# A change to a kernel

A Trainium2 kernel in raw Bass. Each change is traced through the code before it is run; then its result is given, and at the end why.

## The inputs

From the reference program:

~~~python
D_MODEL = 1024
BATCH = 1
SEQ = 256
DEPTH = 2
N_MIXERS = 2
CONV_CHANNELS = D_MODEL
CONV_WIDTH = 31
HEAD_DIM = 64
HEADS_PER_GROUP = 4
DILATION_PAIRS = ((128, 1), (512, 4), (2048, 16))
N_GROUPS = len(DILATION_PAIRS)
N_HEADS = N_GROUPS * HEADS_PER_GROUP
D_ATTN = N_HEADS * HEAD_DIM
N_BUCKETS = 32
REL_MAX_DISTANCE = 2048
D_FF = -(-8 * D_MODEL // (3 * 256)) * 256
EPS = 1e-6
N_CONV_LAYERS = (DEPTH + 1) // 2
N_ATTN_LAYERS = DEPTH // 2
NEG_INF = -1e30
N_EVEN = (DEPTH + 1) // 2
N_ODD = DEPTH // 2
A_HEADS = D_MODEL // (4 * HEAD_DIM)
B_HEADS = D_MODEL // (2 * HEAD_DIM)
IDX_HEADS = 8
IDX_DIM = 64
TOPK_MAX = 256
C_HEADS = D_MODEL // HEAD_DIM
C_KV_HEADS = C_HEADS // 4
WINDOW = 128
FFN_HIDDEN = ((8 * D_MODEL // 3 + 255) // 256) * 256
Q_BLOCK = 128
NORM_EPS = 1e-6
EVEN_COLS = sum(EVEN_SIZES)
ODD_SIZES = (C_HEADS * HEAD_DIM, C_KV_HEADS * HEAD_DIM, C_KV_HEADS * HEAD_DIM)
ODD_COLS = sum(ODD_SIZES)
_drawn_inputs = setup_inputs
def setup_inputs(seed=0):
    out = dict(first_inputs(seed))
    for name, value in second_inputs(seed + 1).items():
        if name != "x":
            out[name + "_2"] = value
    return out
def setup_inputs(seed=0):
    import zlib
    import numpy as np
    out = dict(_drawn_inputs(seed))
    spreads = {}
    factors = {'conv_b_pw1': 4.965,
     'conv_b_dw': 2.94,
     'conv_ln_b': 5.83,
     'conv_b_pw2': 3.888,
     'norm_mix_2': 3.503,
     'norm_ffn_2': 7.197,
     'qn_a_2': 8.0,
     'kn_a_2': 8.0,
     'lam_q1_2': 4.285,
     'lam_k1_2': 3.817,
     'lam_q2_2': 8.0,
     'lam_k2_2': 8.0,
     'subln_a_2': 8.0,
     'qn_b_2': 8.0,
     'kn_b_2': 8.0,
     'qn_c_2': 106.715,
     'kn_c_2': 150.932,
     'sinks_c_2': 200.0}
    for name, (base, spread) in spreads.items():
        noise = np.random.default_rng([zlib.crc32(name.encode()), seed]).standard_normal(out[name].shape)
        drawn = base * np.exp(spread * noise) if base else spread * noise
        out[name] = __import__('jax').numpy.asarray(drawn.astype(out[name].dtype))
    for name, factor in factors.items():
        out[name] = (out[name] * factor).astype(out[name].dtype)
    return out
~~~

## The kernel

This version passes the check below. Parts that the changes do not touch are left out, as marked.

~~~python
from contextlib import ExitStack
import numpy as np
import concourse.bass as bass
from concourse import mybir
F32 = mybir.dt.float32
F32R = mybir.dt.float32r
ALU = mybir.AluOpType
ACT = mybir.ActivationFunctionType
AX = mybir.AxisListType
P = 128
T = 256
D = 1024
KD = 8
# ... lines 14 to 17 left out
BLK = 8
# ... lines 19 to 42 left out
class Product:
    def __init__(self, name, tiles, kts, lead=0, order=None, double=(), banks=(0, 1, 2, 3, 4)):
        self.name, self.tiles, self.kts, self.double, self.banks = name, tiles, kts, double, banks
        self.order = tuple(order or range(kts))
        self.lead = lead
        self.seq = ([(n, kt) for kt in self.order for n in range(lead)]
                    + [(m, kt) for n in range(lead, tiles) if n - 1 not in double
                       for kt in self.order for m in ((n, n + 1) if n in double else (n,))])
PRODUCTS = [
    Product("pw1", 16, KD, 4), Product("pw2", 8, KD, 4),
    Product("gu0", 44, KD, 3, banks=(0, 1, 2, 3, 4, 5)), Product("dn0", 8, KF, 3, banks=(0, 1, 2, 3, 4, 5)),
# ... lines 54 to 60 stand in the diff
]
PROD = {p.name: p for p in PRODUCTS}
def number_products():
    block = slot = mm = 0
    bank_slot, unit_mm = {}, {}
    for p in PRODUCTS:
        p.first_slot, p.block, p.slot, p.bank, p.before, p.tile_mm, p.tile_unit = slot, {}, {}, {}, {}, {}, {}
        for nt in range(p.tiles):
            n = 2 if nt in p.double else 0 if nt - 1 in p.double else 1
            p.slot[nt] = tuple(range(slot, slot + n))
            for s in p.slot[nt]:
                p.bank[s] = p.banks[(s - p.first_slot) % len(p.banks)]
                p.before[s] = bank_slot.get(p.bank[s])
                bank_slot[p.bank[s]] = s
            slot += n
        p.slots = slot - p.first_slot
        p.first_block = block
        for nt, kt in p.seq:
# ... lines 79 to 81 left out
        for nt, kt in p.seq:
            if nt - 1 in p.double:
                continue
            b = p.block[nt, kt] + (nt in p.double)
            last = b % BLK == BLK - 1 or b == total - 1
            for s in p.slot[nt]:
                if last or kt == p.order[-1]:
                    mm += 1
                if kt == p.order[-1]:
                    p.tile_mm[s] = mm
            if last:
                unit_mm[b // BLK] = mm
            if kt == p.order[-1]:
                p.tile_unit[nt] = b // BLK
    return block, slot, unit_mm
N_BLOCKS, N_SLOTS, UNIT_MM = number_products()
N_UNITS = -(-N_BLOCKS // BLK)
def first_unit(name):
    return PROD[name].first_block // BLK
def split_to(name, nt):
    return min(PROD[name].tile_unit[nt] + LOOK, N_UNITS - 1)
def low_to(name, nt):
    v = split_to(name, nt)
    return v if v == N_UNITS - 1 else v - 1
def pool_makes(v):
    mixing = any(first_unit(a) + LOOK <= v < first_unit(b) + LOOK for a, b in (("mixe", "oute"), ("mixo", "outo")))
# ... lines 108 to 113 left out
def number_ada():
    steps, n = {}, 0
    for name, first, last, until in (("gu0", "gu0", "mixd", 33), ("gu1", "gu1", "mixe", 66), ("gu2", "gu2", "dn2", 96)):
        a, b = first_unit(first) + LOOK, first_unit(last)
# ... lines 118 to 133 left out
def number_sums():
    at, b = {}, 0
    for name, nt in FFN_SLOTS:
        if b < 6 and ada_done(low_to(name, nt)) >= (b + 1) * 4 * ADA_PARTS:
            at[name, nt] = b
            b += 1
    return at
SUM_AT = number_sums()
# ... lines 142 to 151 stand in the diff
           18: [("top", 6), ("dweigh", 0), ("dfact", 1), ("dscore", 2)],
           19: [("top", 7), ("dnorm", 0), ("dturn", 1), ("dexp", 2)],
           20: [("pick", 0), ("dout", 0), ("dweigh", 1), ("dfact", 2), ("dscore", 3)],
           21: [("dnorm", 1), ("dturn", 2), ("dexp", 3)],
# ... lines 156 to 173 stand in the diff
HH_BEFORE = {1: "pw1", 2: "pw2", 3: "mixd", 4: "outd", 5: "mixe", 6: "oute", 7: "mixo"}
FFN_NORM = (1, 3, 5, 7)
POOL_LOW = (1, 3, 5)
# ... lines 177 to 186 left out
class Tiles:
    def __init__(self, cols_, kind, before=None):
        self.kind = [kind(c) for c in cols_]
        n = dict(before.total) if before else {"query": 0, "key": 0, "value": 0, "plain": 0, "norm": 0, "bank": 0}
# ... lines 191 to 196 left out
            n["norm"] += k in ("query", "key")
            n["bank"] += k != "plain"
        self.total = n
# ... lines 200 to 206 stand in the diff
class Queue:
    def __init__(self, e):
        self.e, self.had, self.n, self.own = e, {}, {}, None
    def wait_ge(self, sem, value):
        if self.had.get(sem.num, 0) < value:
            self.had[sem.num] = value
            self.e.wait_ge(sem, value)
    def then_inc(self, ins, sem, by=1):
        self.n[sem.num] = self.n.get(sem.num, 0) + by
# ... lines 216 to 219 left out
class Signals:
    def __init__(self, new):
# ... lines 222 to 251 left out
        self.etr, self.b6, self.ewe, self.b7 = new("etr"), new("b6"), new("ewe"), new("b7")
        self.dsq, self.dno, self.dln, self.yhh, self.yhl = new("dsq"), new("dno"), new("dln"), new("yhh"), new("yhl")
        self.sk, self.osc, self.om, self.oex, self.ofa = new("sk"), new("osc"), new("om"), new("oex"), new("ofa")
        self.osp, self.otr, self.opt, self.owe, self.ohh, self.ohl = (
            new("osp"), new("otr"), new("opt"), new("owe"), new("ohh"), new("ohl"))
def program(nc, wall, ada, x_in, vec_in, wq_in, row_in, rel_in, k128, kdist, koh, kmask, kbias, scratch, uscr, out):
    with ExitStack() as ctx:
        S = Signals(lambda name: ctx.enter_context(nc.semaphore("s_" + name)))
# ... lines 260 to 265 left out
        HH = [sb(f"HH{i}", [P, KD, T + 2], F32R) for i in range(2)]
        HL = [sb(f"HL{i}", [P, KD, T + 2], F32R) for i in range(2)]
# ... lines 268 to 328 left out
        def mod(l, i, nt):
            c = 48 * l + 8 * i + nt
            return MOD[:, c:c + 1]
# ... lines 332 to 335 left out
        def slot_of(name, nt):
            return PROD[name].slot[nt][-1]
        def end_mm(name):
            return PROD[name].tile_mm[slot_of(name, PROD[name].tiles - 1 - (PROD[name].tiles - 2 in PROD[name].double))]
# ... lines 340 to 353 left out
        def tensor_program():
            pe = Queue(nc.tensor)
            def product(name, hh, hl, width, ready, after=None, before=None):
                p = PROD[name]
                for nt, kt in p.seq:
                    if nt - 1 in p.double:
                        continue
                    if before and nt == 0:
# ... lines 362 to 365 left out
                    last = c1 == BLK or p.block[nt, kt] + two == N_BLOCKS - 1
# ... lines 367 to 370 left out
                    for tt, s in enumerate(p.slot[nt]):
                        if kt == p.order[0] and p.before[s] is not None:
                            pe.wait_ge(S.ev, p.before[s] + 1)
# ... lines 374 to 415 left out
            def convolution():
                def after(nt):
                    if nt == 0:
                        total(0)
                    if nt == 2:
                        pe.wait_ge(S.koh, 16)
                        pe.wait_ge(S.rel, 16)
                        pe.wait_ge(S.sd, 1)
                        pe.then_inc(pe.e.matmul(bank[7][0:12, :], rels[:, :], ohs[:, :], start=True, stop=True), S.relm)
# ... lines 425 to 447 left out
                product("pw2", HH[LN_SET], HL[LN_SET], T, lambda kt: pe.wait_ge(S.lnl, kt + 1))
            def feed_forward(f):
                i = FFN_NORM[f]
                def after(nt):
                    if nt == 0:
                        total(i)
                    sums(f"gu{f}", nt)
                product(f"gu{f}", HH[NORM_SET[i]], HL[NORM_SET[i]], T + 2 if f >= 2 else T, norm_ready(i), after)
                product(f"dn{f}", GH, GL, T, lambda kt: pe.wait_ge(S.gl, KF * f + kt + 1),
# ... lines 457 to 460 left out
            def turn(bk, s):
# ... lines 462 to 464 left out
            def weigh(o, v, pt):
                pe.e.matmul(o, v(0), pt[:, 0:256], start=True, stop=False)
                return pe.e.matmul(o[:, 128:256], v(1), pt[:, 256:384], start=False, stop=True)
            def dilated():
                def step(what, hs):
                    heads = (hs, hs + 4, hs + 8)
                    if what == "score":
                        for g, h in enumerate(heads):
                            n = 3 * hs + g
                            pe.wait_ge(S.ev, max(slot_of("mixd", DILATED.index(h // 2)), slot_of("mixd", DILATED.index(6 + h // 2))) + 1)
                            if n >= 2:
                                pe.wait_ge(S.dmax, 7 * ((n - 2) // 3) + 2 * ((n - 2) % 3) + 2)
                            pe.then_inc(scores(bank[4 + n % 2], aQ[rows64(h), h // 2, :], aK[rows64(h), h // 2, :]), S.dsc)
                    if what == "turn":
                        for g in range(3):
                            n = 3 * hs + g
                            pe.wait_ge(S.dsh, 10 * hs + 4 + 2 * (g + 1))
                            if n >= 2:
                                pe.wait_ge(S.dpt, n - 1)
                            pe.then_inc(turn(bank[6 + n % 2], aS[hs % 2][:, g, :]), S.dtr)
                    if what == "weigh":
                        pe.wait_ge(S.dmax, 28)
                        pe.wait_ge(S.ev, PROD["mixd"].first_slot + PROD["mixd"].slots - (2 if hs < 2 else 0))
                        for g, h in enumerate(heads):
                            pe.wait_ge(S.dpt, 3 * hs + g + 1)
                            if hs:
                                pe.wait_ge(S.dhl, 3 * hs)
                            at = V_AT[h // 2] + h % 2 * 64
                            o = bank[4 + g // 2][rows64(h), g % 2 * T:g % 2 * T + T]
                            pe.then_inc(weigh(o, lambda tt: aV[:, tt, at:at + 64], aP[(3 * hs + g) % 6]), S.dwe)
                def after(nt):
                    if nt == 0:
                        total(2)
                    if nt == 11:
                        pe.wait_ge(S.rst, NORM_RST[2] + 1)
                        pe.wait_ge(S.dpt, 2)
                        for tt in range(2):
                            ins = pe.e.transpose(bank[7][:, tt * P:(tt + 1) * P], RST[NORM_RST[2] % 2][:, tt * P:(tt + 1) * P], ident[:, :])
                        pe.then_inc(ins, S.colt)
                    for w, hs in AFTER_D.get(nt, ()):
                        if w == "turn" and hs == 1:
                            pe.wait_ge(S.colc, 1)
                        step(w, hs)
                def before(kt):
                    for w, hs in BEFORE_D.get(kt, ()):
                        step(w, hs)
                product("mixd", HH[NORM_SET[2]], HL[NORM_SET[2]], T, norm_ready(2), after)
                product("outd", HH[YD_SET], HL[YD_SET], T,
                        lambda kt: pe.wait_ge(S.dhl, 3 * (2 * (kt % 2) + 1) + kt // 2 + 1), None, before)
# ... lines 514 to 532 left out
            def even():
                def score_bank(call):
                    n = AT_HEADS[call]
                    if n < 2:
                        pe.wait_ge(S.ev, PROD["mixe"].first_slot)
# ... lines 538 to 546 left out
                def step(what, k):
# ... lines 548 to 557 left out
                    if what == "sscore":
# ... lines 559 to 562 left out
                    if what == "dturn":
                        pe.wait_ge(*free6(AT_BANK6[what, k, 0]))
                        pe.wait_ge(S.efa, 6 * (k + 1))
                        pe.then_inc(turn(bank[6], eS[k % 2][:, 0, :]), S.etr)
                    if what == "sturn":
                        pe.wait_ge(S.esp, 2 * (k + 1))
                        for g in range(2):
                            pe.wait_ge(*free6(AT_BANK6[what, k, g]))
                            pe.then_inc(turn(bank[6], eS[k % 2][:, g, :]), S.etr)
                    if what == "dweigh":
                        if k:
                            pe.wait_ge(S.b7, k)
                        pe.wait_ge(S.b6, AT_BANK6["dturn", k, 0] + 1)
                        pe.wait_ge(S.b5, TE.bank[TE.col[8 + k]] + 1)
                        pe.then_inc(weigh(bank[7][:, 0:T], lambda tt: eV[:, tt, k * P:(k + 1) * P], eP[k % 5]), S.ewe)
                    if what == "dnorm":
# ... lines 579 to 581 left out
                    if what == "sweigh":
                        pe.wait_ge(S.b7, 4 + k)
                        for g in range(2):
                            pe.wait_ge(S.b6, AT_BANK6["sturn", k, g] + 1)
                            ins = weigh(bank[7][rows64(g), 0:T], lambda tt: eV[:, tt, 512:576], eP[(4 + 2 * k + g) % 5])
                        pe.then_inc(ins, S.ewe)
                def after(s):
                    if s == 0:
                        total(4)
                        pe.wait_ge(S.sqa2, 6)
                        pe.wait_ge(S.amod, 4)
                        pe.e.matmul(bank[6][:, 0:T], ones[:, :], SQC[:, :], start=True, stop=False)
                        pe.wait_ge(S.sq2, 8)
                        pe.then_inc(pe.e.matmul(bank[6][:, 0:T], ones[:, :], SQD[:, :], start=False, stop=True), S.tot2)
                    project(TE, s)
                    if s == 8:
                        pe.wait_ge(S.twb, 1)
# ... lines 599 to 613 stand in the diff
                        query_done(TO, hp)
                        key_done(TO, 8)
                        key_done(TO, 9)
                        for g in range(2):
                            n = 2 * hp + g
                            if n < 2:
                                pe.wait_ge(S.ev, PROD["mixo"].first_slot)
# ... lines 621 to 623 left out
                    if what == "turn":
                        pe.wait_ge(S.osp, 2 * (hp + 1))
                        for g in range(2):
                            if hp or g:
                                pe.wait_ge(S.opt, 2 * hp + g)
                            pe.then_inc(turn(bank[6], oS[hp % 3][:, g, :]), S.otr)
                    if what == "weigh":
                        if hp:
                            pe.wait_ge(S.ohl, hp)
                        pe.wait_ge(S.opt, 2 * hp + 2)
                        pe.wait_ge(S.b5, TO.bank[TO.col[10 + hp // 4]] + 1)
                        for g in range(2):
                            kv = (2 * hp + g) // 4
                            ins = weigh(bank[7][rows64(g), 0:T], lambda tt: oV[:, tt, kv * 64:(kv + 1) * 64], oP[(2 * hp + g) % 6])
                        pe.then_inc(ins, S.owe)
                def after(s):
                    if s == 0:
                        total(6)
                    project(TO, s)
                    if s == 9:
# ... lines 644 to 657 stand in the diff
            feed_forward(1)
            even()
            feed_forward(2)
            odd()
            feed_forward(3)
        def scalar_program():
# ... lines 664 to 674 left out
            def norm_high(i, nt):
# ... lines 676 to 678 left out
                act(HH[NORM_SET[i]][:, nt, 0:T], TN[(8 * i + nt) % 3][:, :], ACT.Copy, S.hh)
# ... lines 680 to 699 left out
            def norm_root(i):
# ... lines 701 to 703 left out
                last = {2: "pw1", 4: "gu0", 5: "mixd", 7: "mixe", 9: "gu2"}.get(k)
                if last:
                    root(k, bank[7][:, 0:T], epsb, S.ev, PROD[last].first_slot + PROD[last].slots)
# ... lines 707 to 722 left out
            def residual(name, i, before=None):
                p = PROD[name]
                for kt in p.order if before else ():
                    before(kt)
                    highs(min(p.block[0, kt] // BLK + LOOK, N_UNITS - 1))
                for nt in range(p.tiles):
                    highs(split_to(name, nt))
                    if i is not None:
                        if nt == 0:
                            warm()
                        norm_high(i, nt)
                        square(i, nt)
                        if i == 4:
                            square2(nt)
                    sums(name, nt)
            def convolution():
# ... lines 739 to 760 left out
                for kt in range(KD):
# ... lines 762 to 764 left out
                    act(HH[LN_SET][:, kt, 0:T], SQ8[:, kt, :], ACT.Copy, S.lnh)
                residual("pw2", 1)
                act(cond[:, :], vec[:, VCOL["c"]:VCOL["c"] + 8], ACT.Silu, S.cond)
            def feed_forward(f):
# ... lines 769 to 786 left out
                residual(f"dn{f}", i + 1 if f < 3 else None)
            def dilated():
                def step(what, hs):
                    heads = (hs, hs + 4, hs + 8)
                    ST = aST[hs % 2]
                    if what == "exp":
                        ac.wait_ge(S.dmax, 7 * hs + 7)
                        for g in range(3):
                            for i, (a, b) in enumerate(QB):
                                act(aS[hs % 2][:, g, a:b], aS[hs % 2][:, g, a:b], ACT.Exp, S.dex, scale=1.0,
                                    bias=ST[:, 1, 2 * g + i:2 * g + i + 1], accum_out=ST[:, 2, 2 * g + i:2 * g + i + 1])
                        ac.settle()
                        act(ST[:, 3, :], ST[:, 2, :], ACT.Ln, S.dex)
                    if what == "log":
                        ac.wait_ge(S.dlog, 5 * hs + 5)
                        act(ST[:, 4, :], ST[:, 4, :], ACT.Exp, S.de1)
                    if what == "turn":
                        for n in range(3 * hs, 3 * hs + 3):
                            ac.wait_ge(S.dtr, n + 1)
                            if n >= 6:
                                ac.wait_ge(S.dwe, n - 5)
                            act(aP[n % 6][:, :], bank[6 + n % 2][:, 0:384], ACT.Copy, S.dpt)
                    if what == "weigh":
                        ac.wait_ge(S.mm, end_mm("gu0"))
                        for g, h in enumerate(heads):
                            ac.wait_ge(S.dwe, 3 * hs + max(g, 1) + 1)
                            act(HH[YD_SET][rows64(h), h // 2, 0:T], bank[4 + g // 2][rows64(h), g % 2 * T:g % 2 * T + T],
                                ACT.Copy, S.dhh)
                for nt in range(18):
                    if nt - 1 in PROD["mixd"].double:
                        continue
                    highs(split_to("mixd", nt))
# ... lines 819 to 821 left out
                    for w, hs in AFTER_D.get(nt, ()):
                        step(w, hs)
                def before(kt):
                    for w, hs in BEFORE_D.get(kt, ()):
                        step(w, hs)
                residual("outd", 3, before)
            def project(tiles, s, gain, outs):
# ... lines 829 to 849 left out
                if 0 <= m < len(k):
                    t, b = TM[m % 6], bcol[m % 6]
                    ac.wait_ge(S.ev, slot_of("mixe" if tiles is TE else "mixo", m) + 1)
# ... lines 853 to 861 left out
            def even():
# ... lines 863 to 873 left out
                def step(what, k):
# ... lines 875 to 880 left out
                    if what in ("dexp", "sexp"):
# ... lines 882 to 888 left out
                    if what in ("dturn", "sturn"):
                        for g in range(2 if what == "sturn" else 1):
# ... lines 891 to 895 left out
                    if what == "dweigh":
                        ac.wait_ge(S.ewe, k + 1)
                        ac.wait_ge(S.b7, k)
                        act(eTD[:, :], bank[7][:, 0:T], ACT.Square, S.dsq)
                    if what == "dnorm":
# ... lines 901 to 904 left out
                    if what == "dout":
                        ac.wait_ge(S.b7, k + 1)
                        act(HH[YE_SET][:, k, 0:T], eOB[k % 2][:, :], ACT.Copy, S.yhh)
                    if what == "sweigh":
                        ac.wait_ge(S.ewe, 4 + k + 1)
# ... lines 910 to 916 stand in the diff
                        ac.wait_ge(S.tot, 5)
                        act(TMP[8][:, :], bank[7][:, 0:T], ACT.Copy, S.twa, scale=EPS)
                        ac.wait_ge(S.twb, 1)
                        root(5, TMP[8][:, :], epse, S.ev, PROD["mixd"].first_slot + PROD["mixd"].slots)
                        root(6, bank[7][:, 0:T], epsb, S.ev, PROD["gu1"].first_slot + PROD["gu1"].slots)
                    project(TE, s, gain_of, outs)
                    if s == TE.col[16] + 4:
# ... lines 924 to 933 stand in the diff
                    if c >= 10:
                        return oV[:, :, (c - 10) * P:(c - 9) * P]
# ... lines 936 to 940 left out
                def step(what, hp):
                    if what == "exp":
                        ac.wait_ge(S.om, 7 * hp + 7)
                        ST = oST[hp % 3]
                        for g in range(2):
                            for i, (a, b) in enumerate(QB):
                                act(oS[hp % 3][:, g, a:b], oS[hp % 3][:, g, a:b], ACT.Exp, S.oex, scale=0.125,
                                    bias=ST[:, 1, 2 * g + i:2 * g + i + 1], accum_out=ST[:, 2, 2 * g + i:2 * g + i + 1])
                        act(ST[:, 4, :], ST[:, 4, :], ACT.Exp, S.oex)
                    if what == "turn":
                        for n in (2 * hp, 2 * hp + 1):
                            ac.wait_ge(S.otr, n + 1)
                            if n >= 6:
                                ac.wait_ge(S.owe, (n - 6) // 2 + 1)
                            act(oP[n % 6][:, :], bank[6][:, 0:384], ACT.Copy, S.opt)
                    if what == "weigh":
# ... lines 957 to 963 stand in the diff
                        norm_root(6)
                    project(TO, s, gain_of, outs)
                    if s == TO.col[9] + 4:
# ... lines 967 to 976 stand in the diff
            feed_forward(1)
            even()
# ... lines 979 to 981 left out
        def vector_program():
# ... lines 983 to 1007 left out
            def lows(upto):
                for v in range(made[0], upto + 1):
                    if not pool_makes(v):
                        dv.wait_ge(S.hi, v + 1)
                        tt(wlo[v % RING][:, :], raw[v % RAW][:, :], whi[v % RING][:, :].bitcast(F32), ALU.subtract, S.lov)
                    for _ in range(ADA_AFTER.get(v, 0)):
                        ada_step()
                made[0] = max(made[0], upto + 1)
# ... lines 1016 to 1023 left out
            def norm_lows(i, nt):
                if nt not in POOL_LOW:
                    dv.wait_ge(S.hh, 8 * i + nt + 1)
                    tt(HL[NORM_SET[i]][:, nt, 0:T], TN[(8 * i + nt) % 3][:, :], HH[NORM_SET[i]][:, nt, 0:T].bitcast(F32),
# ... lines 1028 to 1031 left out
            def ended(name, nt, at=0):
                p = PROD[name]
                s = p.slot[nt][at]
                dv.wait_ge(S.mm, p.tile_mm[s])
                return bank[p.bank[s]]
            def rooted(name):
                k = NORM_RST[{"pw1": 0, "gu0": 1, "mixd": 2, "gu1": 3, "mixe": 4, "gu2": 5, "mixo": 6, "gu3": 7}[name]]
                dv.wait_ge(S.rst, 7 if name == "mixe" else k + 1)
                return RST[k % 2]
            def shift(i):
                c = {4: 0, 5: 24, 6: 48, 7: 72}[i]
                src = MOD[:, c:c + 8].unsqueeze(2).broadcast_to([P, KD, 2])
                hh, hl = HH[NORM_SET[i]][:, :, T:T + 2], HL[NORM_SET[i]][:, :, T:T + 2]
# ... lines 1045 to 1066 left out
            def residual(name, i, scale, op, before=None):
                p = PROD[name]
                for kt in p.order if before else ():
                    before(kt)
                    lows(min(p.block[0, kt] // BLK + LOOK, N_UNITS - 1) - 1)
                for nt in range(p.tiles):
                    lows(low_to(name, nt))
                    ps = ended(name, nt)
                    j = 7 if i is None else i - 1
                    dv.wait_ge(S.sq, 8 * j + nt + 1)
                    if j == 4:
                        dv.wait_ge(S.xf, KD)
                    else:
                        dv.wait_ge(S.xg, 8 * j + nt + 1)
                    stt(X[:, nt, :], ps[:, 0:T], scale(nt), X[:, nt, :], op, ALU.add, S.ev)
                    if i is not None:
                        dv.settle()
                        gained(i, nt)
                        norm_lows(i, nt)
                    turned_sums(name, nt)
            def convolution():
# ... lines 1088 to 1100 left out
                for kt in range(KD):
# ... lines 1102 to 1104 left out
                    if kt in (3, 5):
                        lows(kt // 2 - 1)
# ... lines 1107 to 1113 left out
                for nt in range(16):
                    lows(low_to("pw1", nt))
# ... lines 1116 to 1206 left out
            def dilated():
                def step(what, hs):
# ... lines 1209 to 1248 left out
                    if what == "weigh":
                        for g, h in enumerate(heads):
                            dv.wait_ge(S.dhh, 3 * hs + max(g, 1) + 1)
                            tt(HL[YD_SET][rows64(h), h // 2, 0:T], bank[4 + g // 2][rows64(h), g % 2 * T:g % 2 * T + T],
                               HH[YD_SET][rows64(h), h // 2, 0:T].bitcast(F32), ALU.subtract, S.dhl)
                p, place = PROD["mixd"], 0
                for nt in range(18):
                    if nt - 1 in p.double:
                        continue
                    lows(low_to("mixd", nt))
                    if nt == 0:
                        inverse(NORM_RST[2])
                    for w, hs in AFTER_D.get(nt, ()):
                        step(w, hs)
                    if nt == 0:
                        dv.wait_ge(S.mm, end_mm("dn0"))
                    if nt in p.double:
                        for at in range(2):
                            ps = ended("mixd", nt, at)
# ... lines 1268 to 1270 left out
                    else:
                        ps, c = ended("mixd", nt), DILATED[nt]
                        o = aQ[:, c, :] if c < 6 else aK[:, c - 6, :]
                        stt(o, ps[:, 0:T], 1.0 if c < 6 else 0.125, rooted("mixd")[:, :], ALU.mult, ALU.mult, S.ev)
# ... lines 1275 to 1277 left out
                def before(kt):
                    for w, hs in BEFORE_D.get(kt, ()):
                        step(w, hs)
                residual("outd", 3, lambda nt: 1.0, ALU.mult, before)
# ... lines 1282 to 1299 left out
            def even():
                def step(what, k):
# ... lines 1302 to 1337 left out
                    if what in ("dscore", "sscore") and j >= 2:
# ... lines 1339 to 1345 left out
                    if what == "sscore":
# ... lines 1347 to 1354 left out
                    if what in ("dscore", "sscore"):
                        dv.settle()
                        ts(NM, M, -0.125, None, ALU.mult, None, S.em)
                    if what in ("dfact", "sfact"):
# ... lines 1359 to 1369 left out
                    if what == "dout":
                        dv.wait_ge(S.dln, k + 1)
                        if k >= 2:
                            dv.wait_ge(S.yhl, k - 1)
                            dv.wait_ge(S.yhh, k - 1)
                        stt(eOB[k % 2][:, :], bank[7][:, 0:T], sc[:, 6:7], eTD[:, :], ALU.mult, ALU.mult, S.b7)
                        dv.wait_ge(S.yhh, k + 1)
                        dv.settle()
                        tt(HL[YE_SET][:, k, 0:T], eOB[k % 2][:, :], HH[YE_SET][:, k, 0:T].bitcast(F32), ALU.subtract, S.yhl)
                    if what == "sweigh":
                        dv.wait_ge(S.yhh, 4 + k + 1)
                        tt(HL[YE_SET][:, 4 + k, 0:T], bank[7][:, 0:T], HH[YE_SET][:, 4 + k, 0:T].bitcast(F32), ALU.subtract, S.b7)
# ... lines 1382 to 1388 left out
                dv.then_inc(dv.e.tensor_reduce(sc[:, 0:2], lamt[:, :, :], AX.X, ALU.add), S.lam)
                dv.wait_ge(S.lamx, 1)
                tt(sc[:, 4:5], sc[:, 3:4], sc[:, 2:3], ALU.subtract, S.lam)
# ... lines 1392 to 1398 stand in the diff
                        dv.wait_ge(S.twa, 1)
                        dv.wait_ge(S.tot2, 1)
                        tt(TMP[8][:, :], TMP[8][:, :], bank[6][:, 0:T], ALU.add, S.twb)
# ... lines 1402 to 1407 left out
                            stt(X[:, kt, :], X[:, kt, :], V("fin", kt), RST[0][:, :], ALU.mult, ALU.mult, S.xf)
                    project(TE, "mixe", s, lambda m: eQK[:, EVEN[m] if EVEN[m] < 8 else EVEN[m] - 4, :])
                    for w, k in AFTER_E.get(s, ()):
# ... lines 1411 to 1420 stand in the diff
                    M, NM, DEN, FA, SE = (ST[:, i, :] for i in range(5))
                    if what == "score":
                        sk = oSK[:, 2 * hp:2 * hp + 2, :].rearrange("p a b -> p (a b)")
# ... lines 1424 to 1436 left out
                    if what == "fact":
# ... lines 1438 to 1441 left out
                    if what == "weigh":
                        dv.wait_ge(S.ohh, hp + 1)
                        tt(HL[YO_SET][:, hp, 0:T], bank[7][:, 0:T], HH[YO_SET][:, hp, 0:T].bitcast(F32), ALU.subtract, S.ohl)
                shift(6)
                tt(gqk[:, 2:3], V("qnc"), V("knc"), ALU.mult, S.gqk)
# ... lines 1447 to 1453 stand in the diff
                        inverse(NORM_RST[6])
                    project(TO, "mixo", s, lambda m: oQ[:, ODD[m], :])
                    for w, k in AFTER_O.get(s, ()):
# ... lines 1457 to 1466 stand in the diff
            dilated()
            feed_forward(1, one)
            even()
            feed_forward(2, lambda nt: mod(0, 5, nt))
            odd()
            feed_forward(3, lambda nt: mod(1, 5, nt))
        def pool_program():
# ... lines 1474 to 1477 left out
            def lows(upto):
                for v in range(made[0], upto + 1):
                    if pool_makes(v):
                        po.wait_ge(S.hi, v + 1)
                        tt(wlo[v % RING][:, :], raw[v % RAW][:, :], whi[v % RING][:, :].bitcast(F32), ALU.subtract, S.lop)
                made[0] = max(made[0], upto + 1)
            def norm_lows(i, nt):
                if nt in POOL_LOW:
                    po.wait_ge(S.hh, 8 * i + nt + 1)
                    tt(HL[NORM_SET[i]][:, nt, 0:T], TN[(8 * i + nt) % 3][:, :], HH[NORM_SET[i]][:, nt, 0:T].bitcast(F32),
# ... lines 1488 to 1498 left out
            def residual(name, i, before=None):
                p = PROD[name]
                for kt in p.order if before else ():
                    before(kt)
                    lows(min(p.block[0, kt] // BLK + LOOK, N_UNITS - 1) - 1)
                for nt in range(p.tiles):
                    lows(low_to(name, nt))
# ... lines 1506 to 1517 stand in the diff
                added(0, kt)
            for nt in range(16):
                lows(low_to("pw1", nt))
            residual("pw2", 1)
            def feed_forward(f):
                for nt in range(2 * KF):
                    lows(low_to(f"gu{f}", nt))
                residual(f"dn{f}", FFN_NORM[f] + 1 if f < 3 else None)
# ... lines 1526 to 1528 left out
            def even_step(what, k):
                if what == "sfact":
                    j = 4 + k
                    po.wait_ge(S.efa, 24 + k + 1)
                    factors(eS[j % 2], eST[j % 2][:, 3, :], S.esp)
            def odd_step(what, hp):
# ... lines 1535 to 1555 stand in the diff
            loaded, ada_loaded, stepped = [0], [0], [0]
            def load(o, i, sem):
                sp.then_inc(sp.e.dma_start(o, i), sem, 16)
# ... lines 1559 to 1572 left out
            def lows(upto):
                for v in range(stepped[0], upto + 1):
                    while loaded[0] <= v + RAW and loaded[0] < N_UNITS:
                        load_unit()
                    for _ in range(ADA_AFTER.get(v, 0)):
                        if not ada_loaded[0]:
                            sp.wait_ge(S.bd, 16)
                            sp.wait_ge(S.lnl, KD)
                            for _ in range(ARAW):
                                load_ada()
                        load_ada()
                stepped[0] = max(stepped[0], upto + 1)
            def before(name):
                p = PROD[name]
                for kt in p.order:
                    yield kt
                    lows(min(p.block[0, kt] // BLK + LOOK, N_UNITS - 1) - 1)
            def tiles(name):
                for nt in range(PROD[name].tiles):
                    if nt - 1 not in PROD[name].double:
                        yield nt
                        lows(low_to(name, nt))
            def rest(name):
                for nt in range(PROD[name].tiles):
                    lows(low_to(name, nt))
# ... lines 1598 to 1624 left out
            for nt in range(17):
                if nt < 16:
                    lows(low_to("pw1", nt))
# ... lines 1628 to 1651 left out
            for nt in tiles("mixd"):
                for hs in range(2):
                    if ("score", hs) in AFTER_D.get(nt - 1, ()):
# ... lines 1655 to 1666 left out
            for nt in tiles("mixe"):
                for hd in range(2):
                    if ("dscore", hd) in AFTER_E.get(nt - 1, ()):
                        load_be(hd + 2)
            rest("oute")
# ... lines 1672 to 1682 left out
            for nt in tiles("mixo"):
                for hp in range(5):
                    if ("score", hp) in AFTER_O.get(nt - 1, ()):
                        load_bo(hp + 3)
            load_bo(7)
            rest("outo")
# ... lines 1689 to 1699 left out
def bucket_of(n):
    n = np.maximum(n, 0)
    nf = np.maximum(n, 1).astype(np.float32)
    large = 16 + (np.log(nf / np.float32(16)) / np.float32(np.log(2048 / 16)) * np.float32(16)).astype(np.int32)
# ... lines 1704 to 1794 left out
~~~

## The check

Each version is built for the chip and then run in the instruction-level simulator with its race detector on. The run must end, and the outputs must be finite and agree with the reference within bounds. A version can fail by a data race, a semaphore race, a deadlock, NaN or inf, wrong values, a read of memory that it has not written, or a refusal by the build. The simulator fills memory that was never written with NaN and refuses most reads of bytes that still belong to an earlier tile.

## Change 1, to the kernel above

~~~diff
--- before.py
+++ after.py
@@ -54,7 +54,7 @@
     Product("mixd", 18, KD, 2, double=(12, 14, 16), banks=(0, 1, 2, 3)),
     Product("outd", 8, 6, 2, (0, 2, 4, 1, 3, 5), banks=(0, 1, 2, 3)),
     Product("gu1", 44, KD, 3, banks=(0, 1, 2, 3, 4, 5)), Product("dn1", 8, KF, 3, banks=(0, 1, 2, 3, 4, 5)),
-    Product("mixe", 23, KD, 2, banks=(0, 1, 2)), Product("oute", 8, KD, 2, (0, 1, 4, 2, 5, 3, 6, 7), banks=(0, 1, 2)),
+    Product("mixe", 23, KD, 2, banks=(0, 1, 2)), Product("oute", 8, KD, 2, banks=(0, 1, 2)),
     Product("gu2", 44, KD, 3, banks=(0, 1, 2, 3, 4, 5)), Product("dn2", 8, KF, 3, banks=(0, 1, 2, 3, 4, 5)),
     Product("mixo", 12, KD, 2, banks=(0, 1, 2)), Product("outo", 8, KD, 2, banks=(0, 1, 2)),
     Product("gu3", 44, KD, 3, banks=(0, 1, 2, 3, 4, 5)), Product("dn3", 8, KF, 3, banks=(0, 1, 2, 3, 4, 5)),
@@ -142,10 +142,9 @@
 TURN_AT = {FFN_SLOTS[FFN_SLOTS.index(k) + 1]: b for k, b in SUM_AT.items()}
 assert len(SUM_AT) == 6 and ada_done(N_UNITS) == N_ADA, (SUM_AT, ada_done(N_UNITS))
 AFTER_D = {6: [("score", 0)], 7: [("score", 1), ("exp", 0)], 8: [("log", 0), ("exp", 1)], 9: [("share", 0), ("log", 1)],
-           10: [("turn", 0), ("share", 1)], 11: [("turn", 1)], 12: [("score", 2)], 14: [("score", 3), ("exp", 2)],
-           16: [("log", 2), ("exp", 3), ("weigh", 0)]}
-BEFORE_D = {0: [("weigh", 1), ("share", 2), ("log", 3)], 2: [("turn", 2)], 4: [("share", 3)],
-            1: [("turn", 3), ("weigh", 2), ("weigh", 3)]}
+           10: [("turn", 0), ("share", 1)], 11: [("turn", 1)], 12: [("score", 2), ("score", 3)],
+           14: [("exp", 2), ("log", 2), ("exp", 3), ("weigh", 0)], 16: [("share", 2), ("log", 3), ("weigh", 1)]}
+BEFORE_D = {0: [("turn", 2), ("share", 3)], 4: [("turn", 3), ("weigh", 2)], 1: [("weigh", 3)]}
 AFTER_E = {8: [("gain", 0), ("index", 0)], 9: [("index", 1)], 10: [("index", 2)], 11: [("index", 3)],
            12: [("top", 0)], 13: [("top", 1)], 14: [("top", 2), ("dscore", 0)], 15: [("top", 3), ("dexp", 0)],
            16: [("top", 4), ("dfact", 0), ("dscore", 1)], 17: [("top", 5), ("dturn", 0), ("dexp", 1)],
@@ -156,18 +155,18 @@
            22: [("dout", 1), ("dweigh", 2), ("dfact", 3), ("sscore", 0)],
            23: [("dnorm", 2), ("dturn", 3), ("sexp", 0), ("sscore", 1)],
            24: [("dout", 2), ("dweigh", 3), ("sfact", 0), ("sexp", 1)],
-           25: [("dnorm", 3), ("sturn", 0), ("sfact", 1), ("sscore", 2)]}
-BEFORE_E = {0: [("dout", 3), ("sweigh", 0), ("sturn", 1), ("sexp", 2), ("sscore", 3)],
-            2: [("sweigh", 1), ("sfact", 2), ("sexp", 3)],
-            6: [("sturn", 2), ("sfact", 3), ("sweigh", 2)], 7: [("sturn", 3), ("sweigh", 3)]}
+           25: [("dnorm", 3), ("sturn", 0), ("sfact", 1), ("sscore", 2)],
+           26: [("dout", 3), ("sweigh", 0), ("sturn", 1), ("sexp", 2), ("sscore", 3)],
+           27: [("sweigh", 1), ("sfact", 2), ("sexp", 3)],
+           28: [("sturn", 2), ("sfact", 3)], 29: [("sweigh", 2), ("sturn", 3)], 30: [("sweigh", 3)]}
 AFTER_O = {7: [("score", 0)], 8: [("score", 1), ("exp", 0)], 9: [("score", 2), ("exp", 1), ("fact", 0)],
            10: [("turn", 0), ("score", 3), ("exp", 2), ("fact", 1)],
            11: [("weigh", 0), ("turn", 1), ("score", 4), ("exp", 3), ("fact", 2)],
            12: [("weigh", 1), ("turn", 2), ("score", 5), ("exp", 4), ("fact", 3)],
            13: [("weigh", 2), ("turn", 3), ("score", 6), ("exp", 5), ("fact", 4)],
-           14: [("weigh", 3), ("turn", 4), ("score", 7), ("exp", 6), ("fact", 5)]}
-BEFORE_O = {0: [("weigh", 4), ("turn", 5), ("exp", 7), ("fact", 6)], 3: [("weigh", 5), ("turn", 6), ("fact", 7)],
-            6: [("turn", 7), ("weigh", 6)], 7: [("weigh", 7)]}
+           14: [("weigh", 3), ("turn", 4), ("score", 7), ("exp", 6), ("fact", 5)],
+           15: [("weigh", 4), ("turn", 5), ("exp", 7), ("fact", 6)], 16: [("weigh", 5), ("turn", 6), ("fact", 7)],
+           17: [("turn", 7), ("weigh", 6)], 18: [("weigh", 7)]}
 NORM_SET = (1, 1, 0, 0, 1, 1, 0, 0)
 NORM_RST = (0, 2, 3, 4, 5, 7, 8, 9)
 LN_SET, YD_SET, YE_SET, YO_SET = 0, 1, 0, 1
@@ -200,7 +199,7 @@
         self.col = {c: nt for nt, c in enumerate(cols_)}
 TE = Tiles(EVEN, kind_e)
 TO = Tiles(ODD, kind_o, TE)
-STEPS_E = [x for s in sorted(AFTER_E) for x in AFTER_E[s]] + [x for kt in PROD["oute"].order for x in BEFORE_E.get(kt, ())]
+STEPS_E = [x for s in sorted(AFTER_E) for x in AFTER_E[s]]
 SCORES_E = [(w, k, g) for w, k in STEPS_E if w in ("index", "dscore", "sscore") for g in range(2)]
 BANK6_E = [(w, k, g) for w, k in STEPS_E if w in ("dturn", "dnorm", "sturn") for g in range(2 if w == "sturn" else 1)]
 BANK7_E = [(w, k) for w, k in STEPS_E if w in ("dweigh", "sweigh")]
@@ -599,15 +598,9 @@
                         pe.wait_ge(S.sd, NORM_RST[4] + 2)
                     for w, k in AFTER_E.get(s, ()):
                         step(w, k)
-                    if s == 22:
-                        for t in range(23, 26):
-                            after(t)
-                def before(kt):
-                    for w, k in BEFORE_E.get(kt, ()):
-                        step(w, k)
                 product("mixe", HH[NORM_SET[4]], HL[NORM_SET[4]], T + 2, norm_ready(4), after)
                 product("oute", HH[YE_SET], HL[YE_SET], T,
-                        lambda kt: pe.wait_ge(S.yhl if kt < 4 else S.b7, kt + 1), None, before)
+                        lambda kt: pe.wait_ge(S.yhl if kt < 4 else S.b7, kt + 1), None, lambda kt: after(23 + kt))
             def odd():
                 def step(what, hp):
                     if what == "score":
@@ -644,14 +637,8 @@
                         pe.wait_ge(S.sd, NORM_RST[6] + 1)
                     for w, k in AFTER_O.get(s, ()):
                         step(w, k)
-                    if s == 11:
-                        for t in range(12, 15):
-                            after(t)
-                def before(kt):
-                    for w, k in BEFORE_O.get(kt, ()):
-                        step(w, k)
                 product("mixo", HH[NORM_SET[6]], HL[NORM_SET[6]], T + 2, norm_ready(6), after)
-                product("outo", HH[YO_SET], HL[YO_SET], T, lambda kt: pe.wait_ge(S.ohl, kt + 1), None, before)
+                product("outo", HH[YO_SET], HL[YO_SET], T, lambda kt: pe.wait_ge(S.ohl, kt + 1), None, lambda kt: after(12 + kt))
             convolution()
             feed_forward(0)
             dilated()
@@ -910,7 +897,7 @@
                         act(HH[YE_SET][:, 4 + k, 0:T], bank[7][:, 0:T], ACT.Copy, S.yhh)
                 ac.wait_ge(S.lam, 3)
                 act(sc[:, 2:4], sc[:, 0:2], ACT.Exp, S.lamx)
-                for s in range(26):
+                def slot(s):
                     if s < 23:
                         highs(split_to("mixe", s))
                     if s == 0:
@@ -924,10 +911,9 @@
                         log_exp()
                     for w, k in AFTER_E.get(s, ()):
                         step(w, k)
-                def before(kt):
-                    for w, k in BEFORE_E.get(kt, ()):
-                        step(w, k)
-                residual("oute", 5, before)
+                for s in range(23):
+                    slot(s)
+                residual("oute", 5, lambda kt: slot(23 + kt))
             def odd():
                 def outs(m):
                     c = ODD[m]
@@ -957,7 +943,7 @@
                         ac.wait_ge(S.mm, end_mm("gu2"))
                         ac.wait_ge(S.owe, hp + 1)
                         act(HH[YO_SET][:, hp, 0:T], bank[7][:, 0:T], ACT.Copy, S.ohh)
-                for s in range(15):
+                def slot(s):
                     if s < 12:
                         highs(split_to("mixo", s))
                     if s == 0:
@@ -967,10 +953,9 @@
                         log_exp()
                     for w, k in AFTER_O.get(s, ()):
                         step(w, k)
-                def before(kt):
-                    for w, k in BEFORE_O.get(kt, ()):
-                        step(w, k)
-                residual("outo", 7, before)
+                for s in range(12):
+                    slot(s)
+                residual("outo", 7, lambda kt: slot(12 + kt))
             convolution()
             feed_forward(0)
             dilated()
@@ -1392,7 +1377,7 @@
                 dv.settle()
                 ts(sc[:, 5:6], sc[:, 4:5], -0.2, None, ALU.add, None, S.lam)
                 ts(sc[:, 6:7], V("sub"), 0.8, None, ALU.mult, None, S.lam)
-                for s in range(26):
+                def slot(s):
                     if s < 23:
                         lows(low_to("mixe", s))
                     if s == 0:
@@ -1411,10 +1396,9 @@
                         step(w, k)
                     if s < 23:
                         taken(TE, "mixe", s)
-                def before(kt):
-                    for w, k in BEFORE_E.get(kt, ()):
-                        step(w, k)
-                residual("oute", 5, lambda nt: mod(0, 2, nt), ALU.mult, before)
+                for s in range(23):
+                    slot(s)
+                residual("oute", 5, lambda nt: mod(0, 2, nt), ALU.mult, lambda kt: slot(23 + kt))
             def odd():
                 def step(what, hp):
                     s2, ST = oS[hp % 3], oST[hp % 3]
@@ -1447,7 +1431,7 @@
                 dv.wait_ge(S.mm, end_mm("dn2"))
                 for i in range(2):
                     dv.then_inc(dv.e.tensor_copy(oSK[:, :, i:i + 1], row[:, 256:272].unsqueeze(2)), S.sk)
-                for s in range(15):
+                def slot(s):
                     if s < 12:
                         lows(low_to("mixo", s))
                     if s == 0:
@@ -1457,10 +1441,9 @@
                         step(w, k)
                     if s < 12:
                         taken(TO, "mixo", s)
-                def before(kt):
-                    for w, k in BEFORE_O.get(kt, ()):
-                        step(w, k)
-                residual("outo", 7, lambda nt: mod(1, 2, nt), ALU.mult, before)
+                for s in range(12):
+                    slot(s)
+                residual("outo", 7, lambda nt: mod(1, 2, nt), ALU.mult, lambda kt: slot(12 + kt))
             one = lambda nt: 1.0
             convolution()
             feed_forward(0, one)
@@ -1506,12 +1489,16 @@
                     if i is not None:
                         norm_lows(i, nt)
                         added(i, nt)
-            def projection(name, step, after, before, last):
-                for nt in range(last):
-                    if nt < PROD[name].tiles and nt - 1 not in PROD[name].double:
-                        lows(low_to(name, nt))
-                    for w, k in after.get(nt, ()):
+            def projection(name, after, step):
+                tiles = PROD[name].tiles
+                def slot(s):
+                    if s < tiles:
+                        lows(low_to(name, s))
+                    for w, k in after.get(s, ()):
                         step(w, k)
+                for s in range(tiles):
+                    slot(s)
+                return lambda kt: slot(tiles + kt)
             for kt in range(KD):
                 norm_lows(0, kt)
             for kt in range(KD):
@@ -1535,21 +1522,15 @@
                 if what == "fact":
                     po.wait_ge(S.ofa, 2 * hp + 2)
                     factors(oS[hp % 3], oST[hp % 3][:, 3, :], S.osp)
-            def before_even(kt):
-                for w, k in BEFORE_E.get(kt, ()):
-                    even_step(w, k)
-            def before_odd(kt):
-                for w, k in BEFORE_O.get(kt, ()):
-                    odd_step(w, k)
             feed_forward(0)
-            projection("mixd", None, {}, None, 17)
+            for nt in range(18):
+                if nt - 1 not in PROD["mixd"].double:
+                    lows(low_to("mixd", nt))
             residual("outd", 3)
             feed_forward(1)
-            projection("mixe", even_step, AFTER_E, BEFORE_E, 26)
-            residual("oute", 5, before_even)
+            residual("oute", 5, projection("mixe", AFTER_E, even_step))
             feed_forward(2)
-            projection("mixo", odd_step, AFTER_O, BEFORE_O, 15)
-            residual("outo", 7, before_odd)
+            residual("outo", 7, projection("mixo", AFTER_O, odd_step))
             feed_forward(3)
         def sync_program():
             sp = Queue(nc.sync)
~~~

### Trace

1. The diff, hunk by hunk.
- `Product("oute", ...)` loses its order, so kt runs 0..7 (banks 0, 1, 2).
- `AFTER_D`/`BEFORE_D` move score 3, log 2, exp 3, weigh 0, share 2, log 3, weigh 1, turn 2, share 3, turn 3, weigh 2 and weigh 3. Banks 4 to 7 are touched, with semaphores dsc, dmax, dex, dlog, de1, dsh, dtr, dpt, dwe, dhh, dhl among others.
- `BEFORE_E`/`BEFORE_O` become slots 26..30 of `AFTER_E` and 15..18 of `AFTER_O`. `STEPS_E` then takes only `AFTER_E`.
- TensorE: `before` of oute/outo becomes `after(23 + kt)` and `after(12 + kt)`.
- ScalarE and VectorE: loops become `slot(s)`, with the late slots called from `residual`.
- GpSimd: `projection` returns such a slot function; mixd gets its own `lows` loop.

2. The oute order. TensorE waits `S.yhl if kt < 4 else S.b7, kt + 1`. For kt=4 it needs b7 >= 5: four dout steps (dout 3 at slot 26) plus sweigh 0 (slot 26). The slot called ahead of kt=4 is 27, so both are already issued. kt=5 needs sweigh 1, placed at 27. kt=6 needs sweigh 2 at slot 29 = 23+6, which runs in front of kt=6. kt=7 needs sweigh 3 at slot 30 = 23+7. The counts meet.

3. Odd layer. outo kt waits `S.ohl, kt + 1`. Weigh 4 is at slot 15 = kt 3, weigh 5 at slot 16 = kt 4, weigh 6 at 17 = kt 5, weigh 7 at 18 = kt 6. Each stands ahead of the kt that consumes it, and 0..3 are earlier still, at slots 11 to 14.

4. The old TensorE code already ran `after(23)` to `after(25)` inside `after(22)`. These now run in front of kt=0, 1, 2 of oute. Their steps keep their order. VectorE does slot 22, then `taken(TE, "mixe", 22)`, then slot 23 from `residual`, and TensorE has emitted all of mixe before its slot 23. The late slots therefore wait on tiles that are already taken in order. `project` is left out in part, so its own late trips cannot be checked.

5. Dilated, outd. TensorE waits dhl >= `3 * (2 * (kt % 2) + 1) + kt // 2 + 1`: 4 for kt=0, 5 for kt=2, 6 for kt=4, 10 for kt=1, 12 for kt=5. Weigh 1 sits in `AFTER_D[16]` and gives dhl up to 6; weigh 3 sits in `BEFORE_D[1]` and gives 12. The outd order 0, 2, 4, 1, 3, 5 calls it in front of kt=1. The consumer side is satisfied.

6. Dilated, score 3 at 12. Score needs bank 4 + n%2 free through dmax, and n runs 9, 10, 11 for hs=3. n=11 needs 7*3+2*0+2 = 23, which VectorE raises in score 3 itself after n=9. VectorE handles score 2 then score 3 in the same slot 12, ahead of taking tile 12. The TensorE wait on S.ev there is `max(slot_of(...)) + 1` of Q and K tiles; the entries of `DILATED` are taken for single tiles below 12, so those are already evicted. Nothing blocks here.

7. Dilated, weigh 0 at 14. Slots of mixd: tiles 0..11 take one slot each, 12; tiles 12, 14 and 16 take two each (13, 15, 17 take none). So `slots` = 18, tile 12 holds relative slots 12, 13; tile 14 holds 14, 15; tile 16 holds 16, 17. TensorE, before weigh 0, executes `pe.wait_ge(S.ev, PROD["mixd"].first_slot + PROD["mixd"].slots - (2 if hs < 2 else 0))`, that is S.ev >= first+16. The bank-reuse wait `pe.wait_ge(S.ev, p.before[s] + 1)` shows that S.ev counts one per slot in slot order. The weigh therefore needs slots 14 and 15, both halves of tile 14, evicted.

8. Who evicts tile 14, and when? The VectorE loop for nt=14 is: `lows(low_to("mixd", nt))`, then `for w, hs in AFTER_D.get(nt, ()): step(w, hs)`, and only then `if nt in p.double: for at in range(2): ps = ended("mixd", nt, at)`. At the steps of nt=14, tiles 0..12 are evicted, so S.ev = first+14.

9. Does VectorE's part of weigh 0 block? Its step runs `dv.wait_ge(S.dhh, 3 * hs + max(g, 1) + 1)`: for hs=0, g=0 this is dhh >= 2. dhh is raised by ScalarE's weigh step, `act(HH[YD_SET]..., ACT.Copy, S.dhh)`, behind `ac.wait_ge(S.dwe, 3 * hs + max(g, 1) + 1)` = dwe >= 2. dwe is raised by TensorE's `pe.then_inc(weigh(...), S.dwe)`, which sits behind S.ev >= first+16. S.ev is stuck at first+14 until VectorE passes the step.

10. Could an earlier value satisfy any link? dhh and dwe belong to this one phase, and hs=0 is the first weigh, so both are 0. `Queue.wait_ge` drops a wait only when the same queue has already waited for at least that value; no earlier TensorE wait in mixd asks for first+16, since the bank-reuse waits go to slot s-4, or for mixd's first four slots to a slot ahead of mixd. Lines 1268 to 1270 hold the eviction itself, but it is under the `ended` call printed after the steps. In the old table weigh 0 was at 16, where VectorE had already taken tile 14 and only tile 16 was outstanding; that is exactly what the `- 2` allows.

11. Cycle: VectorE (dhh) -> ScalarE (dwe) -> TensorE (S.ev) -> VectorE's eviction of tile 14. VectorE is in order, as the Trainium skill's page on PSUM states that its queue is strict FIFO, so the later eviction cannot overtake.

12. Weigh 1 at 16 needs the same first+16, with tile 14 taken by then, so it alone would be sound. GpSimd's new mixd loop visits nt=0..12, 14, 16 as the old `range(17)` did.

13. Weighing: the cycle does not depend on timing and stands in the dilated layer of the kernel, ahead of every change to the even and odd layers. The forecast is a hang at weigh 0 in slot 14 of mixd.

Verdict before the run: it deadlocks (chance of passing: 4 in 100).

### Result

The version deadlocked.

~~~text
DeadlockException: Deadlock detected!
simulate(): machine quiescent with 47 timeline(s) still parked — deadlock:
  core 0 I-11561: parked on SemWait { wait: SyncWait { sync_type: semaphore, id: 196, ant_name: Some("s_dwe"), wait_mode: sem_ge_imm, wait_value: Some(2), wait_reg: None }, receive_overhead_ns: 8 }
  core 0 I-14307: parked on SemWait { wait: SyncWait { sync_type: semaphore, id: 197, ant_name: Some("s_dhh"), wait_mode: sem_ge_imm, wait_value: Some(2), wait_reg: None }, receive_overhead_ns: 7 }
[cut]
~~~

## Trying a fix

Steps 7 to 11 found this fault. TensorE's missing increment leaves ScalarE parked on `s_dwe` for 2 and VectorE on `s_dhh` for 2, the waits of weigh 0. Moving `("weigh", 0)` to slot 16 puts tile 14's eviction first and keeps the V dependency intact.

~~~diff
--- before.py
+++ after.py
@@ -144,5 +144,5 @@
 AFTER_D = {6: [("score", 0)], 7: [("score", 1), ("exp", 0)], 8: [("log", 0), ("exp", 1)], 9: [("share", 0), ("log", 1)],
            10: [("turn", 0), ("share", 1)], 11: [("turn", 1)], 12: [("score", 2), ("score", 3)],
-           14: [("exp", 2), ("log", 2), ("exp", 3), ("weigh", 0)], 16: [("share", 2), ("log", 3), ("weigh", 1)]}
+           14: [("exp", 2), ("log", 2), ("exp", 3)], 16: [("weigh", 0), ("share", 2), ("log", 3), ("weigh", 1)]}
 BEFORE_D = {0: [("turn", 2), ("share", 3)], 4: [("turn", 3), ("weigh", 2)], 1: [("weigh", 3)]}
 AFTER_E = {8: [("gain", 0), ("index", 0)], 9: [("index", 1)], 10: [("index", 2)], 11: [("index", 3)],
~~~

At slot 16 VectorE has evicted tile 14, so S.ev reaches first+16 before weigh 0. Weigh 1 then gets dhl 3, and turn 2 gets its dwe counts from weigh 0. Log 2, share 2, log 3, share 3 keep their order. The left-out dilated VectorE waits, and faults in the even or odd layers that the hang hid, remain the risk; their printed step sequences and consumer counts hold. Chance of passing: 82 in 100.

The patched version passed the check.

The pass confirms that weigh 0 at 14 was the fault; the patched version was not run on a chip. The patch cures it: TensorE's S.ev wait can now be met before VectorE waits for dhh. Given up is the earlier place of weigh 0, which returns to 16. Weigh 1 stays at 16, and log 2 and exp 3 stay at 14. Evicting tile 14 ahead of its steps in VectorE's loop is another place; it was not tried.

## Why change 1 failed

The rule is that an engine working in order must not wait, directly or through other engines, for work that it issues only later. Weigh 0 at 14 broke it, since VectorE's loop runs a tile's steps before its eviction; the strict FIFO of its queue comes from the Trainium skill's page on PSUM. Before the change, weigh 0 stood at 16, behind the eviction of tile 14. A chip would hang too (not run): the Trainium skill's page on debugging hangs lists unsatisfiable semaphore waits as a cause.

The trace in hindsight. Steps 7 to 11 decided the case, and they hold.

Step 1 is false in one item: it says that the diff moves "weigh 3". Weigh 3 was and stays in `BEFORE_D` 1; of that entry, turn 3 and weigh 2 left for key 4.

Step 6 rested on the left-out `DILATED`, and step 4 on a `project` seen in part. The patched version keeps the changed scores and late slots, so those doubts close in the simulator. It also keeps weigh 1 at 16, now behind weigh 0 in the same slot, and the pass agrees with what step 12 says of that place.

To carry over. When a consumer step moves to an earlier tile in a shared schedule table, look whether the engine that raises the count the step waits for itself waits, directly or through other engines, for that step. If it does, compare the count with what that engine has reached at that point in its own loop, including whether the loop runs steps before or after its eviction.
